# A change to a kernel

A Trainium2 kernel in Tile for eight cores. Each change is traced through the code before it is run; then its result is given, and at the end why.

## The inputs

From the reference program:

~~~python
D_MODEL = 2048
BATCH = 1
SEQ = 1024
DEPTH = 1
ATT_HEAD_DIM = D_MODEL // 16
ATT_HEADS = 8
ATT_KV_HEADS = 2
ATT_WIDTH = ATT_HEADS * ATT_HEAD_DIM
ATT_KV_WIDTH = ATT_KV_HEADS * ATT_HEAD_DIM
WINDOW = 128
ATT_BLOCK = 128
ROPE_THETA = 10000.0
M_HEADS = 4
M_V_DIM = D_MODEL // 8
M_QK_DIM = M_V_DIM // 2
M_WIDTH = M_HEADS * M_V_DIM
M_QK_WIDTH = M_HEADS * M_QK_DIM
M_CHUNK = 64
MIX_WIDTH = ATT_WIDTH + M_WIDTH
IN_SIZES = (ATT_WIDTH, ATT_KV_WIDTH, ATT_KV_WIDTH, M_QK_WIDTH, M_QK_WIDTH, M_WIDTH, M_WIDTH, 4 * M_HEADS)
IN_WIDTH = ATT_WIDTH + 2 * ATT_KV_WIDTH + 2 * M_QK_WIDTH + 2 * M_WIDTH + 4 * M_HEADS
N_EXPERTS = 16
EXPERT_FF = D_MODEL // 2
CAPACITY_FACTOR = 2
EPS = 1e-6
kernel_name = "hymba_style_swa_mlstm_ec_moe_encoder"
_drawn_inputs = setup_float32
def setup_float32(seed: int = 0) -> dict:
    key = jax.random.key(0)
    ks = jax.random.split(key, 16)
    f32 = jnp.float32
    nrm = lambda k, shape, scale: jax.random.normal(k, shape, f32) * scale
    f_bias = jnp.linspace(3.0, 6.0, M_HEADS, dtype=f32)
    gate_noise = nrm(ks[5], (DEPTH, 4, M_HEADS), 0.1)
    b_gates = gate_noise + jnp.stack([jnp.zeros((M_HEADS,), f32), jnp.zeros((M_HEADS,), f32), f_bias, f_bias])[None]
    return {
        "x": nrm(ks[0], (BATCH, SEQ, D_MODEL), 1.0),
        "c": nrm(ks[1], (BATCH, D_MODEL), 1.0),
        "w_ada": nrm(ks[2], (DEPTH, D_MODEL, 6 * D_MODEL), 0.5 * D_MODEL ** -0.5),
        "b_ada": nrm(ks[3], (DEPTH, 6 * D_MODEL), 0.01),
        "w_in": nrm(ks[4], (DEPTH, D_MODEL, IN_WIDTH), D_MODEL ** -0.5),
        "b_gates": b_gates,
        "q_gain": 1.0 + nrm(ks[6], (DEPTH, ATT_HEAD_DIM), 0.1),
        "k_gain": 1.0 + nrm(ks[7], (DEPTH, ATT_HEAD_DIM), 0.1),
        "sink": nrm(ks[8], (DEPTH, ATT_HEADS), 1.0),
        "m_gain": 1.0 + nrm(ks[9], (DEPTH, M_WIDTH), 0.1),
        "w_out": nrm(ks[10], (DEPTH, MIX_WIDTH, D_MODEL), MIX_WIDTH ** -0.5),
        "w_router": nrm(ks[11], (DEPTH, D_MODEL, N_EXPERTS), D_MODEL ** -0.5),
        "w_gate": nrm(ks[12], (DEPTH, N_EXPERTS, D_MODEL, EXPERT_FF), D_MODEL ** -0.5),
        "w_up": nrm(ks[13], (DEPTH, N_EXPERTS, D_MODEL, EXPERT_FF), D_MODEL ** -0.5),
        "w_down": nrm(ks[14], (DEPTH, N_EXPERTS, EXPERT_FF, D_MODEL), EXPERT_FF ** -0.5),
    }
def setup_float32(seed=0):
    import zlib
    import numpy as np
    out = dict(_drawn_inputs(seed))
    spreads = {}
    factors = {'b_ada': 5.603, 'q_gain': 8.0, 'k_gain': 8.0, 'sink': 8.0, 'm_gain': 4.556}
    for name, (base, spread) in spreads.items():
        noise = np.random.default_rng([zlib.crc32(name.encode()), seed]).standard_normal(out[name].shape)
        drawn = base * np.exp(spread * noise) if base else spread * noise
        out[name] = __import__('jax').numpy.asarray(drawn.astype(out[name].dtype))
    for name, factor in factors.items():
        out[name] = (out[name] * factor).astype(out[name].dtype)
    return out
def setup_inputs():
    return {k: jnp.asarray(v).astype(jnp.bfloat16) for k, v in setup_float32(0).items()}
~~~

## The kernel

This version passes the check below. Parts that the changes do not touch are left out, as marked.

~~~python
import numpy as np
import ml_dtypes
import concourse.bass as bass
from concourse import mybir
from concourse.kernels.custom_comms.mesh import tile_mesh_einops_device
F32 = mybir.dt.float32
BF = mybir.dt.bfloat16
AF = mybir.ActivationFunctionType
OP = mybir.AluOpType
AX = mybir.AxisListType
ALL = ("core_a", "core_b", "hbm")
GROUPS = [list(range(8))]
# ... lines 13 to 43 left out
def kernel(tc, ins, outs):
    nc = tc.nc
    V, S, G, PE, SP = nc.vector, nc.scalar, nc.gpsimd, nc.tensor, nc.sync
    pid = nc.partition_id()
    cs_d, mask_d, f32_d, tok_d, idb_d, iota_d = [
# ... lines 49 to 56 left out
    def coll(out, in_, pat, kind, stream):
        tile_mesh_einops_device(tc, out, in_, replica_groups=GROUPS, stream=stream, **{kind: pat})
    h2all_d = nc.dram_tensor("h2all", [1024, 2048], BF)
    modsend_d = nc.dram_tensor("modsend", [1024], BF)
    modall_d = nc.dram_tensor("modall", [8 * 1024], BF)
    with (
        tc.sbuf_pool(name="const", bufs=1) as cp,
        tc.sbuf_pool(name="big", bufs=1) as big,
    ):
        KB = 1024
        def bt(shape, dt, off, name):
            return big.tile(shape, dt, offset=off, name=name)
        idb = cp.tile([128, 2, 128], BF, name="idb")
        ident, onesb = idb[:, 0, :], idb[:, 1, :]
        cf = cp.tile([128, 5, 128], F32, name="cf")
        iota = cp.tile([128, 1], F32, name="iota")
        mhalf = cp.tile([128, 4], F32, name="mhalf")
        V.memset(mhalf[:], -0.5)
        one1 = cp.tile([1, 1], F32, name="one1")
        V.memset(one1[:], 1.0)
        modT = cp.tile([128, 8, 4], F32, name="modT")
        O0, O1, O2, O3, O4 = 0, 32 * KB, 64 * KB, 96 * KB, 128 * KB
        xT = bt([128, 8, 16, 128], BF, O2, "xT")
        wo = {}
        wl = bt([128, 16, 512], BF, O3, "wl")
        qkr = bt([128, 8, 1024], BF, O3 + 16 * KB, "qkr")
        wkv = bt([128, 16, 512], BF, 48 * KB, "wkv")
        payp = tc.sbuf_pool(name="payp", bufs=1, side="right")
        payload = payp.__enter__().tile([128, 8, 258], BF, name="payload")
        cbc = tc.sbuf_pool(name="cb", bufs=1, side="right")
        cbp = cbc.__enter__()
        cg = cbp.tile([128, 8, 128], BF, name="cg")
        sg = cbp.tile([128, 8, 128], BF, name="sg")
        sink = cp.tile([128, 1], F32, name="sink")
        ca32 = cp.tile([128, 16], F32, name="ca32")
        wgt = cbp.tile([128, 16, 16], BF, name="wgt")
        ca = cp.tile([128, 16], BF, name="ca")
        ppc = tc.psum_pool(name="pbp", bufs=1)
        pp = ppc.__enter__()
# ... lines 96 to 102 stand in the diff
            return pp.tile([128, 512], F32, tag="pv", name="pv", bufs=2)
        def after(dma, ev):
            tc.add_manual_dep(dma.ins, ev.ins.name,
                              mybir.DependencyInfo(mybir.DependencyClass.Sync, mybir.DependencyReason.DATA),
                              reason="prefetch pacing")
        def rstd(out, ssum, n):
            G.tensor_scalar(out, ssum, 1.0 / n, EPS, OP.mult, OP.add)
            G.tensor_tensor(out, out, mhalf[:, 0:out.shape[-1]], OP.pow)
        def ada(t, ps, h0=0, nh=2):
            for k in range(16):
                PE.matmul(ps, lhsT=ca[:, k:k + 1], rhs=t[:, k, h0:h0 + nh].rearrange("p c n -> p (c n)"),
                          start=(k == 0), stop=(k == 15))
# ... lines 115 to 118 left out
        adat = [bt([128, 16, 2, 256], BF, 0, "ada0")]
        man = tc.manual_schedule(engines={mybir.EngineType.PE, mybir.EngineType.Activation, mybir.EngineType.DVE, mybir.EngineType.SP})
        man.__enter__()
        with tc.sbuf_pool(name="pa", bufs=1) as pa:
            x_sb = pa.tile([128, 2048], BF, name="x_sb")
            SP.dma_start(out=x_sb[:], in_=x_d[0])
            c_sb = pa.tile([128, 16], BF, name="c_sb")
            S.dma_start(out=c_sb[:], in_=ins["c"][0].rearrange("(p k) -> p k", k=16))
            for h in range(2):
                SP.dma_start(out=adat[0][:, :, h, :], in_=ada_v[:, :, h, bass.ds(pid * 256, 256)])
            SP.dma_start(out=idb[:], in_=idb_d[:])
            ba = pa.tile([1, 2, 256], BF, name="ba")
            bav = b_ada.rearrange("o (c n) -> o c n", c=6)
            SP.dma_start(out=ba[:], in_=bav[:, 0:2, bass.ds(pid * 256, 256)])
            SP.dma_start(out=wgt[:], in_=wv[:, :, 4608:4624])
            bg = cbp.tile([128, 16], BF, name="bg")
            SP.dma_start(out=bg[:], in_=ins["b_gates"][0].rearrange("a b -> (a b)").partition_broadcast(128))
            SP.dma_start(out=cf[:], in_=f32_d[:])
# ... lines 137 to 140 left out
            V.tensor_tensor(ca32[:], c_sb[:], e1[:], OP.mult)
            V.tensor_copy(ca[:], ca32[:])
            sq = pa.tile([128, 2048], BF, name="sq")
            ss = pa.tile([128, 1], F32, name="ss")
            S.activation(sq[:], x_sb[:], AF.Square, accum_out=ss[:])
# ... lines 146 to 151 left out
            tp = ps_st(BF)
            for k in range(16):
                PE.transpose(tp[:, k * 128:(k + 1) * 128], xn[:, k * 128:(k + 1) * 128], ident)
            V.tensor_copy(xsend[:, 0:8, :], tp[:, 0:1024].rearrange("p (j t) -> p j t", j=8))
            coll(xT[:, :, 0:8, :], xsend[:, 0:8, :], "R p k t -> S p R k t", "repeat", "xa")
            row = pa.tile([1, 512], F32, name="row")
            mps = ps_pv()
            for h in range(2):
                ps = ps_mm()
                ada(adat[0], ps[0:1, 0:256], h, 1)
                V.tensor_tensor(row[:, h * 256:(h + 1) * 256], ps[0:1, 0:256], ba[:, h], OP.add)
                for j in (2 * h, 2 * h + 1):
                    PE.matmul(mps[:, j:j + 1], lhsT=row[0:1, j * 128:(j + 1) * 128], rhs=one1[:], start=True, stop=True)
# ... lines 165 to 167 left out
            coll(modT[:], msend[:], "R p f -> S p R f", "repeat", "m1")
            ev_b = S.copy(xsend[:, 8:16, :], tp[:, 1024:2048].rearrange("p (j t) -> p j t", j=8))
            after(ev_b, ev_ms)
            coll(xT[:, :, 8:16, :], xsend[:, 8:16, :], "R p k t -> S p R k t", "repeat", "xb")
            xo = pa.tile([128, 16, 128], BF, name="xo")
            for k in range(16):
                ev = V.tensor_scalar(xo[:, k, :], xsend[:, k, :], modT[:, k // 2, 2 + k % 2:3 + k % 2],
                                     modT[:, k // 2, k % 2:k % 2 + 1], OP.mult, OP.add)
                if k == 0:
                    ev_m = ev
            after(SP.dma_start(out=wl[:, :, 0:128], in_=wv[:, :, bass.ds(1536 + (pid % 2) * 512 + mh * 128, 128)]), ev_m)
            gp = ps_pv()
            for k in range(16):
                PE.matmul(gp[:, 0:16], lhsT=xo[:, k, :], rhs=wgt[:, k, :], start=(k == 0), stop=(k == 15))
# ... lines 182 to 184 left out
            coll(gsb[:], gown[:], "R p f -> S p R f", "repeat", "gates")
            for q in range(2):
                d = SP.dma_start(out=wkv[:, q * 8:(q + 1) * 8, :], in_=wv[:, q * 8:(q + 1) * 8, 1024:1536])
                if q == 0:
                    after(d, ev_g)
            rope1 = pa.tile([128, 2, 64], F32, name="rope1")
            SP.dma_start(out=rope1[:], in_=cs_d[:, :, bass.ds(pid, 1), :].rearrange("p z o f -> p z (o f)"))
            gk = pa.tile([128, 128], BF, name="gk")
            SP.dma_start(out=gk[:], in_=ins["k_gain"][0].partition_broadcast(128))
            rope = pa.tile([128, 2, 8, 64], F32, name="rope")
            SP.dma_start(out=rope[:], in_=cs_d[:])
            gq = pa.tile([128, 128], BF, name="gq")
            SP.dma_start(out=gq[:], in_=ins["q_gain"][0].partition_broadcast(128))
            for o, s0 in ((128, 2560), (256, 0), (384, 3584)):
                SP.dma_start(out=wl[:, :, o:o + 128], in_=wv[:, :, bass.ds(s0 + pid * 128, 128)])
            mask = cbp.tile([128, 3, 128], F32, name="mask")
            SP.dma_start(out=mask[:], in_=mask_d[:])
            sinkb = cp.tile([128, 1], BF, name="sinkb")
            SP.dma_start(out=sinkb[:], in_=ins["sink"][0, bass.ds(pid, 1)].partition_broadcast(128))
            mgain = cbp.tile([128, 128], BF, name="mgain")
            SP.dma_start(out=mgain[:], in_=ins["m_gain"][0, bass.ds(pid * 128, 128)].partition_broadcast(128))
            SP.dma_start(out=iota[:], in_=iota_d[:])
            for k in range(16):
# ... lines 208 to 210 left out
                else:
                    V.tensor_scalar(xT[:, :, k, :], xT[:, :, k, :], sc_, sh_, OP.mult, OP.add)
                if k == 7:
                    V.tensor_tensor(gsb[:], gsb[:], bg[:].rearrange("p (o f) -> p o f", o=1).to_broadcast([128, 8, 16]), OP.add)
# ... lines 215 to 295 left out
            for h in range(2):
                ps = ps_mm()
                for k in range(16):
                    PE.matmul(ps[:], lhsT=wl[:, k, 0:128], rhs=xT[:, h * 4:(h + 1) * 4, k, :], start=(k == 0), stop=(k == 15))
# ... lines 300 to 302 left out
                S.copy(qks[:, h * 512:(h + 1) * 512], ps[:])
            coll(qkr[:], qks[:], "R p t -> S p R t", "repeat", "qk")
            kvp = ps_mm()
            for k in range(16):
                PE.matmul(kvp[:], lhsT=xo[:, k, :], rhs=wkv[:, k, :], start=(k == 0), stop=(k == 15))
# ... lines 308 to 311 left out
            for z in range(2):
                S.activation(sq[:, z * 128:(z + 1) * 128], kvp[:, z * 128:(z + 1) * 128], AF.Square, accum_out=ss2[:, z:z + 1])
            rstd(ss2[:], ss2[:], 128)
            S.copy(kvs[:, 2:4, :], kvp[:, 256:512].rearrange("p (z f) -> p z f", z=2))
            ck = pa.tile([128, 2, 128], F32, name="ck")
            for h in range(2):
                V.tensor_tensor(ck[:, 0, h * 64:(h + 1) * 64], rope1[:, 0], gk[:, h * 64:(h + 1) * 64], OP.mult)
            V.scalar_tensor_tensor(ck[:, 1, 0:64], rope1[:, 1], -1.0, gk[:, 64:128], OP.mult, OP.mult)
            V.tensor_tensor(ck[:, 1, 64:128], rope1[:, 1], gk[:, 0:64], OP.mult)
            kr = pa.tile([128, 2, 128], F32, name="kr")
            ktok = pa.tile([128, 2, 128], BF, name="ktok")
            for z in range(2):
                o = z * 128
                V.scalar_tensor_tensor(kr[:, 0, :], kvp[:, o:o + 128], ss2[:, z:z + 1], ck[:, 0, :], OP.mult, OP.mult)
                V.scalar_tensor_tensor(kr[:, 1, 0:64], kvp[:, o + 64:o + 128], ss2[:, z:z + 1], ck[:, 1, 0:64], OP.mult, OP.mult)
                V.scalar_tensor_tensor(kr[:, 1, 64:128], kvp[:, o:o + 64], ss2[:, z:z + 1], ck[:, 1, 64:128], OP.mult, OP.mult)
                V.tensor_tensor(ktok[:, z, :], kr[:, 0, :], kr[:, 1, :], OP.add)
            kvr = bt([128, 8, 4, 128], BF, 8 * KB, "kvr")
            def kv_tail():
                tr = ps_tr()
                for z in range(2):
                    PE.transpose(tr[:, z * 128:(z + 1) * 128], ktok[:, z, :], ident)
                V.tensor_copy(kvs[:, 0:2, :], tr[:, 0:256].rearrange("p (z t) -> p z t", z=2))
                coll(kvr[:], kvs[:], "R p z f -> S p R z f", "repeat", "kv")
            gf = pa.tile([128, 128], F32, name="gf")
            V.tensor_scalar_mul(gf[:], gq[:], 128.0 ** -0.5)
            for h in range(2):
                gv = gf[:, h * 64:(h + 1) * 64].rearrange("p (o f) -> p o f", o=1).to_broadcast([128, 8, 64])
                gw = gf[:, (1 - h) * 64:(2 - h) * 64].rearrange("p (o f) -> p o f", o=1).to_broadcast([128, 8, 64])
                V.tensor_tensor(cg[:, :, h * 64:(h + 1) * 64], rope[:, 0], gv, OP.mult)
                V.tensor_tensor(sg[:, :, h * 64:(h + 1) * 64], rope[:, 1], gw, OP.mult)
            V.tensor_scalar_mul(sg[:, :, 0:64], sg[:, :, 0:64], -1.0)
            def pass2(b, ps, k0, k1):
                for k in range(k0, k1):
                    PE.matmul(ps[:, 0:384], lhsT=xT[:, b, k, :], rhs=wl[:, k, 128:512], start=(k == 0), stop=(k == 15))
            ps20 = ps_mm()
            pass2(0, ps20, 0, 8)
            next(chain)
            pass2(0, ps20, 8, 14)
            kv_tail()
            pass2(0, ps20, 14, 16)
# ... lines 353 to 356 left out
        wg_v = [ins["w_gate"][0, e].rearrange("(k p) f -> p k f", p=128) for e in range(2)]
        wu_v = [ins["w_up"][0, e].rearrange("(k p) f -> p k f", p=128) for e in range(2)]
        wd_v = [ins["w_down"][0, e].rearrange("(k p) f -> p k f", p=128) for e in range(2)]
        def load_w(view, off, name, nk, nf, evs=()):
            if off is None:
                t = s4p.tile([128, nk, nf], BF, name=name, tag=name)
            else:
                t = bt([128, nk, nf], BF, off, name)
            for q in range(4):
                d = SP.dma_start(out=t[:, q * nk // 4:(q + 1) * nk // 4, :], in_=view[:, q * nk // 4:(q + 1) * nk // 4, :])
                if q < len(evs):
                    after(d, evs[q])
            return t
        with (
            tc.sbuf_pool(name="pb", bufs=1) as pb,
            tc.sbuf_pool(name="pb2", bufs=2) as pb2,
        ):
            adat.append(bt([128, 16, 2, 256], BF, O3 + 16 * KB, "ada1"))
            adat.append(bt([128, 16, 2, 256], BF, 48 * KB, "ada2"))
# ... lines 376 to 378 left out
            G.memset(mv[:], 1.0)
# ... lines 380 to 387 left out
            for c2 in (2, 1):
                for h in range(2):
                    pre_chunks.append((adat[c2][:, :, h, :], ada_v[:, :, c2 * 2 + h, bass.ds(pid * 256, 256)]))
            for c in (2, 3, 4, 5, 0, 1, 6, 7):
                pre_chunks.append((c, wov[:, c * 2:c * 2 + 2, :]))
            def prefetch(ev, n=1):
                for _ in range(n):
                    if pre_chunks:
                        o_, i_ = pre_chunks.pop(0)
                        if isinstance(o_, int):
# ... lines 398 to 408 stand in the diff
                D = pb2.tile([128, 9, 128], BF, name="D")
                if j > 0:
                    S.activation(D[:, 0:j, :], NB[:, 1, 0:j, :], AF.Exp, bias=A[:, 32 + j:33 + j], scale=-1.0)
                S.activation(D[:, j:8, :], NB[:, 0, j:8, :], AF.Exp, bias=A[:, j:j + 1], scale=-1.0)
                S.activation(D[:, 8, :], NB[:, 1, j, :], AF.Exp, bias=A[:, 32 + j:33 + j], scale=-1.0)
                G.affine_select(D[:, j, :], D[:, j, :], pattern=[[1, 128]], compare_op=OP.is_ge, fill=0.0, base=0,
                                channel_multiplier=-1)
                G.affine_select(D[:, 8, :], D[:, 8, :], pattern=[[-1, 128]], compare_op=OP.is_ge, fill=0.0, base=0,
                                channel_multiplier=1)
                return D
            def mlstm_st(j):
                st = ps_st()
                for h in range(2):
                    PE.matmul(st[:, h * 512:(h + 1) * 512], lhsT=mqk[:, 1, j * 128:(j + 1) * 128],
                              rhs=mqk[:, 0, h * 512:(h + 1) * 512], start=True, stop=True)
                return st
            def mlstm_w(j, st, D):
                V.scalar_tensor_tensor(W[:, j, 0:8, :], st[:].rearrange("p (b t) -> p b t", b=8), QS, D[:, 0:8, :], OP.mult, OP.mult)
                V.scalar_tensor_tensor(W[:, j, 8, :], st[:, j * 128:(j + 1) * 128], QS, D[:, 8, :], OP.mult, OP.mult)
            def post2(b, ps):
                ss1 = pb2.tile([128, 1], F32, name="ss1")
                junk = pb2.tile([128, 128], BF, name="junk")
                S.activation(junk[:], ps[:, 128:256], AF.Square, accum_out=ss1[:])
                S.copy(mv[:, b, 0:128], ps[:, 0:128])
                th = pb2.tile([128, 128], F32, name="th")
                ev = S.activation(th[:], ps[:, 256:384], AF.Tanh, scale=0.5)
                rstd(ss1[:], ss1[:], 128)
                return lambda: post2b(b, ps, ss1, th, ev)
            def post2b(b, ps, ss1, th, ev):
                r1 = pb2.tile([128, 128], F32, name="r1")
                r2 = pb2.tile([128, 128], F32, name="r2")
                rk = pb2.tile([128, 128], BF, name="rk")
                V.scalar_tensor_tensor(r1[:], ps[:, 128:256], ss1[:], cg[:, b, :], OP.mult, OP.mult)
                V.scalar_tensor_tensor(r2[:, 0:64], ps[:, 192:256], ss1[:], sg[:, b, 0:64], OP.mult, OP.mult)
                V.scalar_tensor_tensor(r2[:, 64:128], ps[:, 128:192], ss1[:], sg[:, b, 64:128], OP.mult, OP.mult)
                G.tensor_tensor(rk[:], r1[:], r2[:], OP.add)
                V.scalar_tensor_tensor(sig[:, b, :], th[:], 1.0, mgh[:], OP.add, OP.mult)
                return rk, ev
            def q_tr(b, rk):
                tr = ps_tr()
                PE.transpose(tr[:, 0:128], rk[:], ident)
                V.tensor_copy(qT[:, b * 128:(b + 1) * 128], tr[:, 0:128])
# ... lines 451 to 453 left out
            def att_a1(n):
# ... lines 455 to 458 left out
                for q in range(nk):
                    PE.matmul(sp[:, q * 128:(q + 1) * 128], lhsT=qT[:, n * 128:(n + 1) * 128], rhs=kvl[:, lo + q, 0, :],
                              start=True, stop=True)
                return sp
            def att_a2(n, sp):
# ... lines 464 to 468 left out
                V.tensor_tensor_reduce(sm[:, 0:L], sp[:, 0:L], mask[:, mo_:mo_ + nk, :].rearrange("p a b -> p (a b)"),
                                       1.0, sink[:], OP.add, OP.max, mx[:])
                V.tensor_scalar_mul(mx[:], mx[:], -1.0)
                P = pb2.tile([128, 384], BF, name="P")
                rs = pb2.tile([128, 2], F32, name="rs")
                S.activation(P[:, 0:L], sm[:, 0:L], AF.Exp, bias=mx[:], accum_out=rs[:, 0:1])
                S.activation(rs[:, 1:2], sink[:], AF.Exp, bias=mx[:])
                ri = pb2.tile([128, 1], F32, name="ri")
                V.tensor_tensor(ri[:], rs[:, 0:1], rs[:, 1:2], OP.add)
# ... lines 478 to 480 left out
            def att_b(n, P):
                lo, nk = span(n)
                L = nk * 128
                tr = ps_tr()
                for q in range(nk):
                    PE.transpose(tr[:, q * 128:(q + 1) * 128], P[:, q * 128:(q + 1) * 128], ident)
                PT = pb2.tile([128, 384], BF, name="PT")
                V.tensor_copy(PT[:, 0:L], tr[:, 0:L])
                return PT
            def att_c(n, PT):
                lo, nk = span(n)
                po = ps_pv()
                for q in range(nk):
                    PE.matmul(po[:, 0:128], lhsT=kvl[:, lo + q, 1, :], rhs=PT[:, q * 128:(q + 1) * 128],
                              start=(q == 0), stop=(q == nk - 1))
                return S.copy(payload[:, n, 0:128], po[:, 0:128])
            def out_a(i):
# ... lines 498 to 500 left out
                for j in range(i + 1):
                    PE.matmul(pf[:, 0:129], lhsT=W[:, j, i, :], rhs=mv[:, j, 0:129], start=(j == 0), stop=(j == i))
                for j in range(i, 8):
                    PE.matmul(pbk[:, 0:129], lhsT=W[:, j, 8 if j == i else i, :], rhs=mv[:, j, 0:129], start=(j == i), stop=(j == 7))
                dn = pb2.tile([128, 2], F32, name="dn")
                V.scalar_tensor_tensor(dn[:], dens, -1.0, thr[:, :, i], OP.mult, OP.max)
# ... lines 507 to 509 left out
                S.mul(h1[:], pf[:, 0:128], dn[:, 0:1])
                hm = pb2.tile([128, 128], F32, name="hm")
                V.scalar_tensor_tensor(hm[:], pbk[:, 0:128], dn[:, 1:2], h1[:], OP.mult, OP.add)
                junk2 = pb2.tile([128, 128], BF, name="junk2")
                S.activation(junk2[:], hm[:], AF.Square, accum_out=ssq[:, i:i + 1])
                hg = pb2.tile([128, 128], BF, name="hg")
                G.tensor_tensor(hg[:], hm[:], sig[:, i, :], OP.mult)
                return hg
            def out_b(i, hg):
                tr = ps_tr()
# ... lines 520 to 529 stand in the diff
                    V.tensor_copy(kvl[:], kvr[:].rearrange("p r (z h) f -> p r z h f", z=2)[:, :, :, bass.ds(kvh, 1), :]
                                  .rearrange("p r z o f -> p r z (o f)"))
                if 0 <= it - 1 < 8:
                    post = post2(it - 1, pss[it - 1])
                    stDs[it - 1] = mlstm_d(it - 1)
                if 0 <= it - 2 < 8:
# ... lines 536 to 542 stand in the diff
                    q_tr(it - 1, rks[it - 1])
# ... lines 544 to 565 stand in the diff
                    for i in ((it - 10) * 2, (it - 10) * 2 + 1):
# ... lines 567 to 573 stand in the diff
            prefetch(ev)
# ... lines 575 to 649 stand in the diff
            rsum = pd.tile([128, 1], F32, name="rsum")
            S.activation(aff[:], lg[:], AF.Exp, bias=nm[:], accum_out=rsum[:])
            V.reciprocal(rsum[:], rsum[:])
# ... lines 653 to 674 stand in the diff
                eq = pd.tile([128, 8, 128], F32, name="eq", tag="C4")
                for b in range(8):
                    G.tensor_scalar(eq[:, b, :], arow[:, b * 128:(b + 1) * 128], affr[:, b, e:e + 1], None, OP.is_equal)
                equ = pd.tile([128, 8, 128], BF, name=f"equ{e}", tag=f"equ{e}")
# ... lines 679 to 691 stand in the diff
                        V.tensor_scalar(Gm[:, (b + 1) * 128:], arow[:, (b + 1) * 128:], a, None, OP.is_le)
                    for h in range(2):
                        PE.matmul(rk_ps[:, h * 512:(h + 1) * 512], lhsT=onesb, rhs=Gm[:, h * 512:(h + 1) * 512],
                                  start=(b == 0), stop=False)
                for h in range(2):
# ... lines 697 to 797 stand in the diff
~~~

## The check

Each version is built for the chip and then run in the instruction-level simulator with its race detector on. The run must end, and the outputs must be finite and agree with the reference within bounds. A version can fail by a data race, a semaphore race, a deadlock, NaN or inf, wrong values, a read of memory that it has not written, or a refusal by the build. The simulator fills memory that was never written with NaN and refuses most reads of bytes that still belong to an earlier tile. Tile gives a tile its slot at its first write; tiles of one tag take their slots in the order in which the code first writes them, while other ready work may be reordered; a deadlock over slots is found when the kernel is built.

## Change 1, to the kernel above

~~~diff
--- before.py
+++ after.py
@@ -96,7 +96,7 @@
         def ps_mm():
             return pp.tile([128, 512], F32, tag="mm", name="mm", bufs=2)
         def ps_tr():
-            return pp.tile([128, 1024], BF, tag="tr", name="tr", bufs=2)
+            return pp.tile([128, 1024], BF, tag="tr", name="tr", bufs=1)
         def ps_st(dt=F32):
             return pp.tile([128, 1024 if dt == F32 else 2048], dt, tag="st", name="st", bufs=1)
         def ps_pv():
@@ -398,11 +398,17 @@
                             wo[o_] = bt([128, 2, 2048], BF, o_ * 8 * KB, f"wo{o_}")
                             o_ = wo[o_][:]
                         after(SP.dma_start(out=o_, in_=i_), ev)
-            def gemv(c2):
-                ps = ps_mm()
-                ada(adat[c2], ps[0:1, :])
-                sl = slice((c2 - 1) * 512, c2 * 512)
-                V.tensor_tensor(br[:, 1, sl], ps[0:1, :], br[:, 0, sl], OP.add)
+            def gemv(c2, k0):
+                if k0 == 0:
+                    gvs[c2] = pp.tile([128, 512], F32, tag="gv", name="gv", bufs=1)
+                ps = gvs[c2][0:1, :]
+                for k in range(k0, k0 + 8):
+                    PE.matmul(ps, lhsT=ca[:, k:k + 1], rhs=adat[c2][:, k].rearrange("p c n -> p (c n)"),
+                              start=(k == 0), stop=(k == 15))
+                if k0 == 8:
+                    sl = slice((c2 - 1) * 512, c2 * 512)
+                    V.tensor_tensor(br[:, 1, sl], ps, br[:, 0, sl], OP.add)
+            gvs = {}
             br = pb.tile([1, 2, 1024], BF, name="br")
             SP.dma_start(out=br[:, 0].rearrange("o (c n) -> o c n", c=4), in_=bav[:, 2:6, bass.ds(pid * 256, 256)])
             def mlstm_d(j):
@@ -520,10 +526,14 @@
                 PE.transpose(tr[:, 0:128], hg[:], ident)
                 return V.tensor_copy(payload[:, i, 128:256], tr[:, 0:128])
             rks, Ps, PTs, hgs, stDs, sps, pss = {}, {}, {}, {}, {}, {}, {0: ps20}
-            for it in range(1, 13):
+            for it in range(1, 12):
                 if it < 8:
                     pss[it] = ps_mm()
-                    pass2(it, pss[it], 0, 16)
+                    pass2(it, pss[it], 0, 8)
+                if 0 <= it - 4 < 8:
+                    PTs[it - 4] = att_b(it - 4, Ps[it - 4])
+                if it < 8:
+                    pass2(it, pss[it], 8, 16)
                 if it == 1:
                     V.tensor_copy(mqk[:], qkr[:, bass.ds(mh * 2, 2), :])
                 if it == 2:
@@ -536,7 +546,7 @@
                     mlstm_w(it - 2, *stDs[it - 2])
                 if 0 <= it - 1 < 8:
                     rks[it - 1], ev = post()
-                    prefetch(ev, 2 if it == 1 else 1)
+                    prefetch(ev, 2)
                 if 0 <= it - 3 < 8:
                     Ps[it - 3] = att_a2(it - 3, sps[it - 3])
                 if 0 <= it - 1 < 8:
@@ -544,22 +554,18 @@
                     stDs[it - 1] = (mlstm_st(it - 1), stDs[it - 1])
                 if 0 <= it - 2 < 8:
                     sps[it - 2] = att_a1(it - 2)
-                if 0 <= it - 3 < 8:
-                    PTs[it - 3] = att_b(it - 3, Ps[it - 3])
                 if 0 <= it - 4 < 8:
                     ev = att_c(it - 4, PTs[it - 4])
-                    if it > 8:
-                        prefetch(ev)
+                if 5 <= it <= 8:
+                    gemv(2 if it < 7 else 1, ((it - 5) % 2) * 8)
                 if it == 8:
-                    gemv(2)
-                if it == 9:
-                    gemv(1)
                     SP.dma_start(out=modsend_d[:].rearrange("(o n) -> o n", o=1), in_=br[:, 1])
                     coll(modall_d[:], modsend_d[:], "R c -> S (R c)", "repeat", "m2")
                     modb = bt([128, 3, 8, 256], BF, O3 + 16 * KB, "modb")
                     x_sb = bt([128, 2048], BF, O3 + 28 * KB, "x_sb2")
                     mod_v = modall_d[:].rearrange("(r c n) -> c r n", r=8, c=4)
                     SP.dma_start(out=x_sb[:], in_=x_d[0])
+                if it == 10:
                     for c in range(3):
                         SP.dma_start(out=modb[:, c], in_=mod_v[c].partition_broadcast(128))
                 if it >= 10:
@@ -567,7 +573,9 @@
                         hgs[i] = out_a(i)
                         if i > 0:
                             ev = out_b(i - 1, hgs[i - 1])
-            for i in range(6, 8):
+                if it == 9:
+                    wg0 = load_w(wg_v[0], O2, "wg0", 16, 1024)
+            for i in range(4, 8):
                 hgs[i] = out_a(i)
                 ev = out_b(i - 1, hgs[i - 1])
             ev = out_b(7, hgs[7])
@@ -575,75 +583,88 @@
             V.tensor_copy(payload[:, :, 256], ssq[:])
             ev = V.tensor_tensor(payload[:, :, 257], ssq[:], payload[:, :, 256], OP.subtract)
             prefetch(ev, 99)
-            wg0 = load_w(wg_v[0], O2, "wg0", 16, 1024)
         ppc.__exit__(None, None, None)
         cbc.__exit__(None, None, None)
         s4c = tc.sbuf_pool(name="s4", bufs=1)
         s4p = s4c.__enter__()
-        wu0 = load_w(wu_v[0], None, "wu0", 16, 1024)
-        kpc = tc.sbuf_pool(name="keep", bufs=1)
-        kp = kpc.__enter__()
-        selT = kp.tile([128, 2, 1024], BF, name="selT")
-        gate = kp.tile([128, 2], F32, name="gate")
-        idx = kp.tile([128, 2], mybir.dt.uint32, name="idx")
-        wr = kp.tile([128, 16, 16], BF, name="wr")
         with (
             tc.sbuf_pool(name="pd", bufs=1) as pd,
             tc.psum_pool(name="pdp", bufs=1) as pp,
         ):
+            def bank(dt=F32):
+                return pp.tile([128, 512 if dt == F32 else 1024], dt, tag="bk", name="bk", bufs=4)
+            selT = pd.tile([128, 2, 1024], BF, name="selT")
+            gate = pd.tile([128, 2], F32, name="gate")
+            idx = pd.tile([128, 2], mybir.dt.uint32, name="idx")
+            wr = pd.tile([128, 16, 16], BF, name="wr")
             SP.dma_start(out=wr[:], in_=ins["w_router"][0].rearrange("(k p) e -> p k e", p=128))
+            g2 = pd.tile([128, 256], BF, name="g2")
+            SP.dma_start(out=g2[:], in_=modsend_d[768:1024].partition_broadcast(128))
             mix = pd.tile([128, 8, 258], BF, name="mix", tag="C4")
             coll(mix[:], payload[:], "R p S f -> S p R f", "rearrange", "mix")
+            mb = modb[:].rearrange("p c r n -> p c (r n)")
+            sc2 = pd.tile([128, 2048], BF, name="sc2", tag="B4")
+            V.tensor_scalar_add(sc2[:], mb[:, 2, :], 1.0)
+            h2T = pd.tile([128, 16, 128], BF, name="h2T", tag="A4")
+            def to_T(src, n):
+                tp = bank(BF)
+                for j in range(4):
+                    k = n * 4 + j
+                    PE.transpose(tp[:, j * 128:(j + 1) * 128], src[:, k * 128:(k + 1) * 128], ident)
+                S.copy(h2T[:, n * 4:(n + 1) * 4, :], tp[:, 0:512].rearrange("p (j t) -> p j t", j=4))
+            def route(ps, n):
+                for k in range(n * 4, n * 4 + 4):
+                    PE.matmul(ps, lhsT=h2T[:, k, :], rhs=wr[:, k, :], start=(k == 0), stop=(k == 15))
+            lg_ps = pp.tile([128, 1024], F32, tag="rk", name="lg", bufs=2)
+            c0_ps = pp.tile([128, 1024], F32, tag="rk", name="c0", bufs=2)
+            for n in range(4):
+                to_T(mb[:, 1], n)
+                route(c0_ps[:, 0:16], n)
+            c0 = pd.tile([128, 16], F32, name="c0s")
+            V.tensor_copy(c0[:], c0_ps[:, 0:16])
             sq4 = pd.tile([128, 4], F32, name="sq4")
             sqm = pd.tile([128, 16], F32, name="sqm")
-            V.tensor_copy(sqm[:].rearrange("p (s f) -> p s f", f=2), mix[:, :, 256:258])
+            ev_mix = V.tensor_copy(sqm[:].rearrange("p (s f) -> p s f", f=2), mix[:, :, 256:258])
             V.tensor_reduce(sq4[:], sqm[:].rearrange("p (m g) -> p m g", m=4), AX.X, OP.add)
             rstd(sq4[:], sq4[:], 256)
+            wu0 = load_w(wu_v[0], None, "wu0", 16, 1024, [ev_mix])
             dg = pd.tile([128, 4, 128], F32, name="dg", tag="equ0")
             for m in range(4):
                 V.tensor_scalar_mul(dg[:, m, :], cf[:, 0, :], sq4[:, m:m + 1])
             ms = pd.tile([128, 8, 128], BF, name="ms", tag="equ1")
-            mb = modb[:].rearrange("p c r n -> p c (r n)")
             ssd = pd.tile([128, 4], F32, name="ssd")
             junk = pd.tile([128, 512], BF, name="junkd")
-            x1 = pd.tile([128, 2048], F32, name="x1")
-            sc2 = pd.tile([128, 2048], BF, name="sc2", tag="B4")
-            V.tensor_scalar_add(sc2[:], mb[:, 2, :], 1.0)
+            x1 = pd.tile([128, 2048], F32, name="x1", tag="x1")
+            u = pd.tile([128, 2048], BF, name="u", tag="B5")
             for n in range(4):
-                po = pp.tile([128, 512], F32, tag="po", name="po", bufs=3)
+                po = bank()
                 for k in range(16):
                     if n == 0 and k == 8:
-                        rb = pp.tile([128, 512], F32, tag="rb", name="rb")
+                        rb = bank()
                         PE.matmul(rb[:], lhsT=cf[:, 3, :], rhs=dg[:].rearrange("p m t -> p (m t)"), start=True, stop=True)
                         for m in range(4):
                             V.tensor_tensor(ms[:, 2 * m:2 * m + 2, :], mix[:, 2 * m:2 * m + 2, 128:256],
                                             rb[:, m * 128:(m + 1) * 128].rearrange("p (o t) -> p o t", o=1).to_broadcast([128, 2, 128]), OP.mult)
                     lh = mix[:, k, 0:128] if k < 8 else ms[:, k - 8, :]
                     PE.matmul(po[:], lhsT=lh, rhs=wo[k // 2][:, k % 2, n * 512:(n + 1) * 512], start=(k == 0), stop=(k == 15))
+                    if n > 0 and k == 11:
+                        to_T(u, n - 1)
+                        if n > 1:
+                            route(lg_ps[:, 0:16], n - 2)
                 sl = slice(n * 512, (n + 1) * 512)
                 tmp = pd.tile([128, 512], F32, name="tmp", bufs=2)
                 V.tensor_tensor(tmp[:], po[:], mb[:, 0, sl], OP.mult)
                 V.tensor_tensor(x1[:, sl], tmp[:], x_sb[:, sl], OP.add)
+                V.tensor_tensor(u[:, sl], x1[:, sl], sc2[:, sl], OP.mult)
                 S.activation(junk[:], x1[:, sl], AF.Square, accum_out=ssd[:, n:n + 1])
+            to_T(u, 3)
+            for n in (2, 3):
+                route(lg_ps[:, 0:16], n)
             r2 = pd.tile([128, 1], F32, name="r2d")
             V.tensor_reduce(r2[:], ssd[:], AX.X, OP.add)
             rstd(r2[:], r2[:], 2048)
-            wd0 = load_w(wd_v[0], O0, "wd0", 8, 2048)
-            h2 = pd.tile([128, 2048], BF, name="h2")
-            h2T = pd.tile([128, 16, 128], BF, name="h2T", tag="A4")
-            lg = pp.tile([128, 16], F32, tag="rb", name="lg")
-            for n in range(4):
-                sl = slice(n * 512, (n + 1) * 512)
-                tmp = pd.tile([128, 512], F32, name="tmp", bufs=2)
-                V.scalar_tensor_tensor(tmp[:], x1[:, sl], r2[:], sc2[:, sl], OP.mult, OP.mult)
-                (G if n % 2 == 0 else V).tensor_tensor(h2[:, sl], tmp[:], mb[:, 1, sl], OP.add)
-                tp = pp.tile([128, 1024], BF, tag="po", name="tpd", bufs=3)
-                for j in range(4):
-                    k = n * 4 + j
-                    PE.transpose(tp[:, j * 128:(j + 1) * 128], h2[:, k * 128:(k + 1) * 128], ident)
-                S.copy(h2T[:, n * 4:(n + 1) * 4, :], tp[:, 0:512].rearrange("p (j t) -> p j t", j=4))
-                for k in range(n * 4, n * 4 + 4):
-                    PE.matmul(lg[:], lhsT=h2T[:, k, :], rhs=wr[:, k, :], start=(k == 0), stop=(k == 15))
+            lg = pd.tile([128, 16], F32, name="lgs")
+            V.scalar_tensor_tensor(lg[:], lg_ps[:, 0:16], r2[:], c0[:], OP.mult, OP.add)
             nm = pd.tile([128, 1], F32, name="nm")
             V.tensor_reduce(nm[:], lg[:], AX.X, OP.max, negate=True)
             aff = pd.tile([128, 16], F32, name="aff")
@@ -653,22 +674,24 @@
             ev_a = V.tensor_scalar_mul(aff[:], aff[:], rsum[:])
             affr = pd.tile([128, 8, 2], F32, name="affr")
             coll(affr[:], aff[:].rearrange("p (s f) -> p s f", f=2), "R p S f -> S p R f", "rearrange", "aff")
-            h2s = pd.tile([128, 2048], BF, name="h2s", tag="B4")
-            after(S.copy(h2s[:], h2[:]), ev_a)
-            coll(h2all_d[:].rearrange("(r p) d -> p r d", p=128), h2s[:], "R p d -> S p R d", "repeat", "h2")
+            h2 = pd.tile([128, 2048], BF, name="h2", tag="h2")
+            for n in range(4):
+                sl = slice(n * 512, (n + 1) * 512)
+                ev_h = V.scalar_tensor_tensor(h2[:, sl], u[:, sl], r2[:], mb[:, 1, sl], OP.mult, OP.add)
+            coll(h2all_d[:].rearrange("(r p) d -> p r d", p=128), h2[:], "R p d -> S p R d", "repeat", "h2")
+            wd0 = load_w(wd_v[0], O0, "wd0", 8, 2048, [ev_h])
+            tokrow = bt([128, 1024], F32, O3 + 8 * KB, "tokrow")
+            SP.dma_start(out=tokrow[:], in_=tok_d[:].partition_broadcast(128))
             x1b = bt([128, 2048], BF, O3 + 28 * KB, "x1b")
             S.copy(x1b[:], x1[:])
-            tokrow = bt([128, 1024], F32, O3 + 8 * KB, "tokrow")
-            SP.dma_start(out=tokrow[:], in_=tok_d[:].partition_broadcast(128))
-            wg1 = load_w(wg_v[1], O1, "wg1", 16, 1024)
-            arows, eqs, rks = [], [], []
+            arows, eqs = [], []
             for e in range(2):
                 diag = pd.tile([128, 8, 128], F32, name="diag", tag="A4")
                 for b in range(8):
-                    V.tensor_scalar_mul(diag[:, b, :], cf[:, 0, :], affr[:, b, e:e + 1])
+                    ev_d = V.tensor_scalar_mul(diag[:, b, :], cf[:, 0, :], affr[:, b, e:e + 1])
                 arow = bt([128, 1024], F32, O3 + e * 4 * KB, f"arow{e}")
                 for h in range(2):
-                    ar = pp.tile([128, 512], F32, tag="po", name="arp", bufs=3)
+                    ar = bank()
                     PE.matmul(ar[:], lhsT=cf[:, 3, :], rhs=diag[:, h * 4:(h + 1) * 4, :].rearrange("p b t -> p (b t)"),
                               start=True, stop=True)
                     S.copy(arow[:, h * 512:(h + 1) * 512], ar[:])
@@ -679,13 +702,15 @@
                 G.tensor_tensor(equ[:], eq[:], cf[:, 4:5, :].to_broadcast([128, 8, 128]), OP.mult)
                 arows.append(arow)
                 eqs.append(equ)
-            gi = 0
-            for e in range(2):
+            wg1 = load_w(wg_v[1], O1, "wg1", 16, 1024, [ev_d])
+            xeT = pd.tile([128, 2, 16, 128], BF, name="xeT", tag="x1")
+            xrs = []
+            def rank(e):
                 rk_ps = pp.tile([128, 1024], F32, tag="rk", name="rk_ps", bufs=2)
                 arow = arows[e]
                 for b in range(8):
+                    gi = e * 8 + b
                     Gm = bt([128, 1024], BF, O3 + 12 * KB + (gi % 8) * 2 * KB, f"Gm{gi}")
-                    gi += 1
                     a = affr[:, b, e:e + 1]
                     V.tensor_scalar(Gm[:, 0:(b + 1) * 128], arow[:, 0:(b + 1) * 128], a, None, OP.is_lt)
                     if b < 7:
@@ -697,101 +722,93 @@
                     PE.matmul(rk_ps[:, h * 512:(h + 1) * 512], lhsT=onesb,
                               rhs=eqs[e][:, h * 4:(h + 1) * 4, :].rearrange("p b t -> p (b t)"), start=False, stop=True)
                 V.tensor_scalar(selT[:, e, :], rk_ps[:], iota[:], None, OP.is_equal)
-                jk = pd.tile([128, 1024], F32, name="eq", tag="C4")
+                jk = pd.tile([128, 1024], F32, name="jk", tag="C4")
                 fi = pd.tile([128, 1], F32, name=f"fi{e}")
                 V.scalar_tensor_tensor(jk[:], selT[:, e, :], 1.0, tokrow[:], OP.mult, OP.mult, accum_out=fi[:])
                 V.tensor_copy(idx[:, e:e + 1], fi[:])
-            for e in range(2):
-                jk = pd.tile([128, 1024], F32, name="eq", tag="C4")
-                V.scalar_tensor_tensor(jk[:], selT[:, e, :], 1.0, arows[e][:], OP.mult, OP.mult, accum_out=gate[:, e:e + 1])
-        payp.__exit__(None, None, None)
-        with (
-            tc.sbuf_pool(name="pe", bufs=1) as pe_,
-            tc.psum_pool(name="pep", bufs=1) as pp,
-        ):
-            def bank(dt=F32):
-                return pp.tile([128, 512 if dt == F32 else 1024], dt, tag="bk", name="bk", bufs=4)
-            g2 = pe_.tile([128, 256], BF, name="g2")
-            SP.dma_start(out=g2[:], in_=modsend_d[768:1024].partition_broadcast(128))
-            wu1 = load_w(wu_v[1], O3, "wu1", 16, 1024)
-            xeT = []
-            for e in range(2):
-                xr = pe_.tile([128, 2048], BF, name="xr", tag=f"xy{e}")
+                xr = pd.tile([128, 2048], BF, name=f"xr{e}", tag="A4" if e == 0 else "B4")
                 G.indirect_dma_start(out=xr[:], out_offset=None, in_=h2all_d[:],
                                      in_offset=bass.IndirectOffsetOnAxis(ap=idx[:, e:e + 1], axis=0))
-                xt = pe_.tile([128, 16, 128], BF, name=f"xeT{e}")
-                xeT.append((xr, xt))
+                xrs.append(xr)
+            def gates(e):
+                jk = pd.tile([128, 1024], F32, name="jk", tag="C4")
+                V.scalar_tensor_tensor(jk[:], selT[:, e, :], 1.0, arows[e][:], OP.mult, OP.mult, accum_out=gate[:, e:e + 1])
             def xe_tr(e):
-                xr, xt = xeT[e]
                 for h in range(2):
                     tp = bank(BF)
                     for j in range(8):
                         k = h * 8 + j
-                        PE.transpose(tp[:, j * 128:(j + 1) * 128], xr[:, k * 128:(k + 1) * 128], ident)
-                    (V.tensor_copy if h == 0 else S.copy)(xt[:, h * 8:(h + 1) * 8, :], tp[:].rearrange("p (j c) -> p j c", j=8))
+                        PE.transpose(tp[:, j * 128:(j + 1) * 128], xrs[e][:, k * 128:(k + 1) * 128], ident)
+                    (V.tensor_copy if h == 0 else S.copy)(xeT[:, e, h * 8:(h + 1) * 8, :], tp[:].rearrange("p (j c) -> p j c", j=8))
+            hts = pd.tile([128, 2, 8, 128], BF, name="hts", tag="h2")
             def gate_up(e, wg, wu):
-                xt = xeT[e][1]
                 gb, ub = [bank(), bank()], [bank(), bank()]
                 for bk_, w in ((gb, wg), (ub, wu)):
                     for k in range(16):
                         for h in range(2):
-                            PE.matmul(bk_[h][:], lhsT=xt[:, k, :], rhs=w[:, k, h * 512:(h + 1) * 512], start=(k == 0), stop=(k == 15))
-                hid = pe_.tile([128, 1024], BF, name="hid")
+                            PE.matmul(bk_[h][:], lhsT=xeT[:, e, k, :], rhs=w[:, k, h * 512:(h + 1) * 512], start=(k == 0), stop=(k == 15))
+                hid = pd.tile([128, 1024], BF, name="hid", tag="equ0")
                 for h in range(2):
-                    sl_ = pe_.tile([128, 512], F32, name="sl_", bufs=1)
+                    sl_ = pd.tile([128, 512], F32, name="sl_", tag="equ1")
                     S.activation(sl_[:], gb[h][:], AF.Silu)
                     V.tensor_tensor(hid[:, h * 512:(h + 1) * 512], sl_[:], ub[h][:], OP.mult)
-                ht = pe_.tile([128, 8, 128], BF, name="ht", bufs=2)
                 for h in range(2):
                     tp = bank(BF)
                     for j in range(4):
                         PE.transpose(tp[:, j * 128:(j + 1) * 128], hid[:, (h * 4 + j) * 128:(h * 4 + j + 1) * 128], ident)
-                    (V.tensor_copy if h == 0 else S.copy)(ht[:, h * 4:(h + 1) * 4, :], tp[:, 0:512].rearrange("p (j c) -> p j c", j=4))
-                return ht
+                    (V.tensor_copy if h == 0 else S.copy)(hts[:, e, h * 4:(h + 1) * 4, :], tp[:, 0:512].rearrange("p (j c) -> p j c", j=4))
             yrs = []
-            def down(e, ht, wd):
-                yt = pe_.tile([128, 2048], BF, name="yt", tag=f"xy{e}")
+            def down(e, wd):
+                yt = pd.tile([128, 2048], BF, name="yt", tag="A4" if e == 0 else "B4")
                 for n in range(4):
                     ps = bank()
                     for k in range(8):
-                        PE.matmul(ps[:], lhsT=ht[:, k, :], rhs=wd[:, k, n * 512:(n + 1) * 512], start=(k == 0), stop=(k == 7))
+                        PE.matmul(ps[:], lhsT=hts[:, e, k, :], rhs=wd[:, k, n * 512:(n + 1) * 512], start=(k == 0), stop=(k == 7))
                     if n % 2 == 0:
                         S.mul(yt[:, n * 512:(n + 1) * 512], ps[:], gate[:, e:e + 1])
                     else:
                         V.tensor_scalar_mul(yt[:, n * 512:(n + 1) * 512], ps[:], gate[:, e:e + 1])
-                yr = pe_.tile([128, 8, 256], BF, name=f"yr{e}") if e == 0 else bt([128, 8, 256], BF, O0, "yr1")
+                yr = pd.tile([128, 8, 256], BF, name="yr0", tag="C4") if e == 0 else bt([128, 8, 256], BF, O0, "yr1")
                 coll(yr[:], yt[:].rearrange("p (s c) -> p s c", s=8), "R p S c -> S p R c", "rearrange", f"y{e}")
                 yrs.append(yr)
-            x1s = pe_.tile([128, 8, 256], BF, name="x1s")
+            rank(0)
+            gates(0)
+            rank(1)
+            xe_tr(0)
+            gates(1)
+            x1s = pd.tile([128, 8, 256], BF, name="x1s", tag="B5")
             coll(x1s[:], x1b[:].rearrange("p (s c) -> p s c", s=8), "R p S c -> S p R c", "rearrange", "x1")
-            xe_tr(0)
-            ht0 = gate_up(0, wg0, wu0)
+            wu1 = load_w(wu_v[1], O3, "wu1", 16, 1024)
+            gate_up(0, wg0, wu0)
             wd1 = load_w(wd_v[1], O2, "wd1", 8, 2048)
             selA = s4p.tile([128, 8, 2, 1024], BF, name="selA", tag="wu0")
             coll(selA[:].rearrange("p r e t -> p r (e t)"), selT[:].rearrange("p e t -> p (e t)"), "R p t -> S p R t", "repeat", "sel")
-            down(0, ht0, wd0)
             xe_tr(1)
-            ht1 = gate_up(1, wg1, wu1)
-            cbs = [pp.tile([128, 2, 256], F32, tag="cb", name=f"cb{q}", bufs=4) for q in range(4)]
+            down(0, wd0)
+            gate_up(1, wg1, wu1)
+            cbs = [pp.tile([128, 4, 256], F32, tag="rk", name=f"cb{q}", bufs=2) for q in range(2)]
             def combine(e, q):
                 for z in range(2):
                     blk = q * 2 + z
                     for r in range(8):
-                        PE.matmul(cbs[q][:, z, :], lhsT=selA[:, r, e, blk * 128:(blk + 1) * 128], rhs=yrs[e][:, r, :],
+                        PE.matmul(cbs[q // 2][:, (q % 2) * 2 + z, :], lhsT=selA[:, r, e, blk * 128:(blk + 1) * 128], rhs=yrs[e][:, r, :],
                                   start=(e == 0 and r == 0 and z == 0), stop=(e == 1 and r == 7 and z == 1))
-            down(1, ht1, wd1)
+            for q in range(4):
+                combine(0, q)
+            down(1, wd1)
             ov = outs[0][0].rearrange("(q z p) (r c) -> q p r z c", z=2, p=128, r=8)
             for q in range(4):
-                combine(0, q)
                 combine(1, q)
-                tmp = pe_.tile([128, 2, 256], F32, name="tmpf", bufs=1)
-                V.tensor_tensor(tmp[:], cbs[q][:], g2[:].rearrange("p (o c) -> p o c", o=1).to_broadcast([128, 2, 256]), OP.mult)
-                ob = pe_.tile([128, 512], BF, name="ob", bufs=2)
-                V.tensor_tensor(ob[:].rearrange("p (z c) -> p z c", z=2), tmp[:], x1s[:, q * 2:q * 2 + 2, :], OP.add)
+                tmp = pd.tile([128, 512], F32, name="tmp", bufs=2)
+                V.tensor_tensor(tmp[:].rearrange("p (z c) -> p z c", z=2), cbs[q // 2][:, (q % 2) * 2:(q % 2) * 2 + 2, :],
+                                g2[:].rearrange("p (o c) -> p o c", o=1).to_broadcast([128, 2, 256]), OP.mult)
+                ob = pd.tile([128, 512], BF, name="ob", bufs=2)
+                V.tensor_tensor(ob[:].rearrange("p (z c) -> p z c", z=2), tmp[:].rearrange("p (z c) -> p z c", z=2),
+                                x1s[:, q * 2:q * 2 + 2, :], OP.add)
                 gt_ = bt([128, 8, 512], BF, O1 + q * 8 * KB, f"gt{q}")
                 coll(gt_[:], ob[:], "R p f -> S p R f", "repeat", f"g{q}")
                 for z in range(2):
                     SP.dma_start(out=ov[q][:, :, z, :], in_=gt_[:, :, z * 256:(z + 1) * 256])
         man.__exit__(None, None, None)
-        kpc.__exit__(None, None, None)
         s4c.__exit__(None, None, None)
+        payp.__exit__(None, None, None)
~~~

### Trace

1. The hunks, in order.
 - `ps_tr` goes from `bufs=2` to `bufs=1` (tag `tr`).
 - `gemv` becomes two halves of 8 k-steps on a new PSUM tag `gv`, kept in `gvs`.
 - The pipeline loop ends at `it == 11`. `att_b` moves to `it - 4`, inside `pass2`.
 - `prefetch` pops 2 chunks a trip; gemv halves run at `it` 5 to 8, `modb` loads at 10, `wg0` at 9; the tail covers `i` 4 to 7.
 - The pools `keep` and `pe` disappear. Their tiles move into `pd`, which stays open to the end, with tags A4, B4, B5, C4, x1, h2, equ0 and equ1. `payp` is left last.
 - Router: `u`, `c0_ps`, `lg_ps`, with `h2` formed later. PSUM is now `bk` (4) and `rk` (2).
 - `rank`, `gates` and the expert phase are reordered; `cbs` takes tag `rk`.

2. PSUM in phase B. `mm` takes 2 banks, `tr` 1, `st` 2 (1024 fp32 = 4 KiB), `pv` 2 and `gv` 1: 8 of 8. In phase D, `bk` takes 4 and `rk` takes 2 × 4 KiB = 4 banks: 8 of 8. PSUM fits in both.

3. `gemv` trips. At `it=5`, `gemv(2,0)` issues k = 0..7 with start at k = 0. At `it=6`, `gemv(2,8)` issues k = 8..15 and adds. `it=7,8` do the same for c2 = 1. `gv` has its own bank, so no other group's start clears its bits. The second `gv` tile waits for the first add, which comes earlier in DVE order. `modsend` at `it=8` follows both adds to `br`.

4. Prefetch order. From the printed appends (an earlier entry in omitted lines would only shift this): `it=1` takes ada2 twice, `it=2` ada1 twice, `it=3` wo2 and wo3, `it=4` wo4 and wo5, `it=5` wo0 and wo1, `it=6` wo6 and wo7. wo6 and wo7 lie at 48–64 KiB, ada2's bytes, and their DMAs are traced before `gemv(2, 8)` of the same trip. Does that lose ada2? A tile's release depends on all its accessors, so the DMA waits for the gemv. The PE up to that gemv needs ada2, loaded at `it=1`, and no DMA queued behind wo6 on SP. SP merely stalls, so there is no cycle.

5. Attention delay. P(n) is written at trip n+3 and read by `att_b(n)` at n+4, before `att_a2(n+1)`. n = 0 gives trips 3 and 4; n = 7 gives 10 and 11, the last trip. `out_a` covers 0–1 at 10, 2–3 at 11 and 4–7 after; `out_b(3)` runs in the tail at i = 4. Every index is covered.

6. `wg0` at O2 on trip 9: xT's last reader is `pass2(7)` at `it=7`. `modb` (112–124 KiB) and `x_sb2` (124–128 KiB) replace ada1, last read at `it=8`. Closed.

7. Router algebra. h2 = x1·r2·sc2 + mb1. With u = x1·sc2, the logits are r2·(u·wr) + mb1·wr, which is `lg_ps * r2 + c0`. mb1 is the same on every partition. `to_T(u, n-1)` runs at k = 11 of n, after u's slice was issued, and `route` covers n = 0, 1 in the loop and 2, 3 after. Rounding moves from h2 to u; the size of any effect on rank cannot be read from the code, but the values are otherwise equal.

8. `rk` slots: c0 and lg, then two `rk_ps`, then two `cb`. Each reader is earlier on DVE than the next need. In `cb`, `(q % 2) * 2 + z` gives each q one 2 KiB bank. Start is only at e = 0, r = 0, z = 0; z = 1 finds clear bits and overwrites, which is the PSUM idiom the Trainium skill allows. `combine(1, q)` then accumulates. Closed.

9. Reused SBUF tags. A4: h2T, diag twice, xr0, yt0. B4: sc2, xr1, yt1. C4: mix, eq, jk, yr0. x1: x1, xeT. h2: h2, hts. Each predecessor's readers come before the successor's need in engine order. `wu1` at O3 waits for arows, Gm and x1b, all of whose readers are issued earlier. No cycle.

10. Does SBUF hold everything now that `pd` lives with `payload`? Bytes per partition, padded to 32. `big`: `wu1` at 96 KiB plus 32 KiB gives 131072. `s4` (`wu0`, `selA`): 32768. `const`, printed tiles only: idb 512, cf 2560, modT 128, ca32 64, and iota, mhalf, one1, sink, ca, sinkb at 32 each = 3456. `payload`: 8·258·2 = 4128, still held, because `payp.__exit__` now follows everything.

11. `pd` after the change:
 - selT 4096, gate 32, idx 32, wr 512, g2 512: 5184.
 - C4 4128 (mix), B4 4096, A4 4096: 17504.
 - c0s 64, sq4 32, sqm 64, equ0 2048, equ1 2048: 21760.
 - ssd 32, junkd 1024, x1 8192, B5 4096: 35104.
 - tmp 2 × 2048, r2d 32, lgs 64, nm 32, aff 64, rsum 32, affr 64: 39488.
 - h2 4096, fi0 and fi1 64, ob 2 × 1024: 45696.

12. Sum: 131072 + 32768 + 3456 + 4128 + 45696 = 217120. The Trainium skill's SBUF page gives 224 KiB active less 16 KiB of descriptor scratch, about 208 KiB = 212992. The sum is over by 4128 bytes, and any unseen `cp` tile adds to it.

13. Cross-check against the passing version. Its `pd` came to 34240 and `keep` to 4672, so the total was 131072 + 32768 + 3456 + 4128 + 38912 = 210336, under the limit. Its `pe` phase, with `payload` gone and 37376 of `pe`, came to 209344. Both fit, so the method agrees with a passing build. The growth is B5 4096, ob 2048, g2 512 and small tiles 128: 6784, against 2656 bytes of room.

14. Could sharing lower it? A tag in `pd` takes `bufs` slots of its largest tile, B5 is a separate tag, and `payload` is in the open right-side pool. `cbc` and the phase B pools are already closed and not counted. Nothing printed lowers the total.

15. Ranking: the walked orderings and PSUM banks close, with wo6 over ada2 the riskiest access, held by ada2's release. The space total is met first and on every schedule, since the build must place the pools. The remaining uncertainty is the exact usable limit, stated only as about 208 KiB. Forecast: the build refuses the kernel for lack of SBUF space in `pd`.

Verdict before the run: the build refuses it (chance of passing: 36 in 100).

### Result

The version was refused by the build.

~~~text
ValueError: Not enough space for pool "pd" with 44.625 kb per partition, max_allocated=0 in MemoryType.SB. There was 40.4375 kb per partition left
Pool allocated at kernel.py:662
~~~

## Trying a fix

Steps 11 and 12 found it: `pd` is 45696 bytes, the message's 44.625 kb, against 40.4375 kb left. A repair must free 4288 bytes. `tmp` and `ob` hold 6144, while `big` has dead bytes at `O3` during both uses, so they move there.

~~~diff
--- before.py
+++ after.py
@@ -653,5 +653,5 @@
                             route(lg_ps[:, 0:16], n - 2)
                 sl = slice(n * 512, (n + 1) * 512)
-                tmp = pd.tile([128, 512], F32, name="tmp", bufs=2)
+                tmp = bt([128, 512], F32, O3 + (n % 2) * 2 * KB, f"tmp{n}")
                 V.tensor_tensor(tmp[:], po[:], mb[:, 0, sl], OP.mult)
                 V.tensor_tensor(x1[:, sl], tmp[:], x_sb[:, sl], OP.add)
@@ -800,8 +800,8 @@
             for q in range(4):
                 combine(1, q)
-                tmp = pd.tile([128, 512], F32, name="tmp", bufs=2)
+                tmp = bt([128, 512], F32, O3 + q * 2 * KB, f"tmpf{q}")
                 V.tensor_tensor(tmp[:].rearrange("p (z c) -> p z c", z=2), cbs[q // 2][:, (q % 2) * 2:(q % 2) * 2 + 2, :],
                                 g2[:].rearrange("p (o c) -> p o c", o=1).to_broadcast([128, 2, 256]), OP.mult)
-                ob = pd.tile([128, 512], BF, name="ob", bufs=2)
+                ob = bt([128, 512], BF, O3 + 8 * KB + q * KB, f"ob{q}")
                 V.tensor_tensor(ob[:].rearrange("p (z c) -> p z c", z=2), tmp[:].rearrange("p (z c) -> p z c", z=2),
                                 x1s[:, q * 2:q * 2 + 2, :], OP.add)
~~~

`pd` falls to 39552 bytes, 38.625 kb, below 40.4375 kb. The early `tmp` tiles follow `wl`, last read in `pass2(7)`, and precede `arow0`; the late ones and `ob` follow `wu1`, last read in `gate_up(1)`. Their waits point backwards, so they add no cycle. What remains is a fault that the refusal hid: a race or slot deadlock in the reordered phases, or the rounding of `u` changing a rank. Chance of passing: 76 in 100.

The patched version passed the check.

The run confirms that the space was the fault and that the orderings, banks and rounding of `u` hold in this check; the patched version was not run on a chip. The patch cures the fault and keeps every part of the change. It gives up some freedom of placement: `arow0` now waits for the early `tmp` tiles, and the late `tmp` and `ob` tiles wait for `wu1`. No run tested either move alone.

## Why change 1 failed

A tag whose tiles take no `offset=` costs its `bufs` slots of its largest tile for as long as its pool is open, which is a rule of the tile pools; the space left is a fact of the build. Before the change, `pd` closed before `pe` opened, so their tiles shared space in turn, and `payp` closed between them. With one pool, the slots of both phases are reserved together beside `payload`, and tiles share bytes only where they share a tag. A tile placed in `big` by offset adds nothing to `pd`; it only waits for the last use of the tiles written earlier on its bytes.

On a chip. The build refuses this version, so no program exists and nothing reaches a chip.

The trace in hindsight. The forecast was right, and steps 10 to 12 decided it. Step 12's excess of 4128 bytes counts printed tiles only; the message shows 160 bytes more. Step 13's totals recount to 210336 and 209344. The message settles step 15's doubt as far as the verdict needs it, since it gives the space left for `pd`; it does not print the limit itself. The refused build ran none of the orderings in steps 3 to 9; the patched version ran them and passed, and with them the rounding that step 7 left open.

To carry over. When a change merges successive SBUF pools into one that stays open, add up every tag's slots together with every other pool open at the same time, each pool whose exit moved later included, and compare the sum with the usable SBUF, in bytes per partition.
